# A change to a kernel

A Trainium2 kernel in raw Bass. Each change is traced through the code before it is run; then its result is given, and at the end why.

## The inputs

From the reference program:

~~~python
D_MODEL = 1024
BATCH = 1
SEQ = 512
DEPTH = 1
D_MIX = D_MODEL
ATTN_WIDTH = D_MIX // 2
HEAD_DIM = 64
N_HEADS = ATTN_WIDTH // HEAD_DIM
CONV_WIDTH = D_MIX - ATTN_WIDTH
CONV_GROUPS = CONV_WIDTH // HEAD_DIM
CONV_K = 31
D_IN = 3 * ATTN_WIDTH + N_HEADS + 2 * CONV_WIDTH
D_FF = int(math.ceil((8 * D_MODEL / 3) / 256) * 256)
Q_BLOCK = 128
N_MOD = 6
EPS = 1e-6
DEPTH_2 = 2
N_A_LAYERS = DEPTH_2 // 2
N_B_LAYERS = DEPTH_2 - N_A_LAYERS
M_EXPAND = 2
M_D_INNER = M_EXPAND * D_MODEL
M_HEADDIM = 64
M_HEADS = M_D_INNER // M_HEADDIM
M_GROUPS = 4
M_D_STATE = 128
M_D_CONV = 4
M_CHUNK = 128
M_CONV_DIM = M_D_INNER + 2 * M_GROUPS * M_D_STATE
M_IN_DIM = 2 * M_D_INNER + 2 * M_GROUPS * M_D_STATE + M_HEADS
SB_HEAD_DIM = 64
SB_HEADS = D_MODEL // SB_HEAD_DIM
SB_WIDTH = SB_HEADS * SB_HEAD_DIM
SB_BLOCK = 128
_drawn_inputs = setup_inputs
def setup_inputs(seed=0):
    out = dict(first_inputs(seed))
    for name, value in second_inputs(seed + 1).items():
        if name != "x":
            out[name + "_2"] = value
    return out
def setup_inputs(seed=0):
    import zlib
    import numpy as np
    out = dict(_drawn_inputs(seed))
    spreads = {}
    factors = {'conv_b': 8.0,
     'conv_ln_g': 3.706,
     'conv_ln_b': 8.0,
     'mix_pre_g': 2.847,
     'mix_post_g': 3.576,
     'ffn_pre_g': 2.721,
     'ffn_post_g': 4.053,
     'ada_b': 3.491,
     'ada_b_2': 4.789,
     'norm_g_2': 2.669,
     'm_conv_b_2': 8.0,
     'm_d_2': 11.914,
     'm_norm_g_2': 4.145,
     'kv_ada_b_2': 8.0,
     'kv_norm_g_2': 8.0}
    for name, (base, spread) in spreads.items():
        noise = np.random.default_rng([zlib.crc32(name.encode()), seed]).standard_normal(out[name].shape)
        drawn = base * np.exp(spread * noise) if base else spread * noise
        out[name] = __import__('jax').numpy.asarray(drawn.astype(out[name].dtype))
    for name, factor in factors.items():
        out[name] = (out[name] * factor).astype(out[name].dtype)
    return out
~~~

## The kernel

This version passes the check below. Parts that the changes do not touch are left out, as marked.

~~~python
from contextlib import ExitStack
import numpy as np
import concourse.bass as bass
from concourse import mybir
F32 = mybir.dt.float32
F32R = mybir.dt.float32r
ALU = mybir.AluOpType
ACT = mybir.ActivationFunctionType
AX = mybir.AxisListType
P = 128
S = 512
TB = S // P
D = 1024
KT = D // P
EPS = 1e-6
NEG = -1.0e30
AW = D // 2
HD = 64
H1 = AW // HD
CT = AW // P
CK = 31
DFF = 2816
FT = DFF // P
MI = 2 * D
MT = MI // P
MH = MI // HD
MG = 4
MN = 128
XT = (MI + 2 * MG * MN) // P
MK = 4
H2 = D // HD
SEGS = [("conv", CT), ("q1", AW // 256), ("k1", AW // 256), ("v1", AW // 256), ("wo", KT // 2),
        ("ffn_in", FT), ("ffn_out", FT // 2), ("xbc", XT // 2), ("z", MT // 2), ("m_out", MT // 2),
        ("k2", KT // 2), ("v2", KT // 2), ("q2", KT // 2), ("z2", KT // 2), ("sb_out", KT // 2)]
FIRST = {}
NPAN = 0
for _name, _n in SEGS:
    FIRST[_name] = NPAN
    NPAN += _n
COUNT = dict(SEGS)
MOD = dict(sh1=0, sc1=8, g1=16, sh2=24, sc2=32, g2=40, msh=48, msc=56, mg=64, kvsh=72, kvsc=80, ssh=88,
           ssc=96, sg=104)
NMOD = 112
NADA = NMOD // 2
ADA_C2 = 24
ADA_FIRST = 10
ADA_OWN = 8
VEC = {}
NVEC = 0
for _name, _n in [("c", KT), ("c2", KT), ("ada_b", NMOD), ("mix_pre", KT), ("mix_post", KT), ("ffn_pre", KT),
                  ("ffn_post", KT), ("conv_w", CT * CK), ("conv_b", CT), ("ln_g", CT), ("ln_b", CT),
                  ("norm2", 2 * KT), ("mconv_w", XT * MK), ("mconv_b", XT), ("m_norm", MT), ("m_d", MT),
                  ("kv_norm", KT), ("final", KT), ("b_f", 1), ("dt_bias", 1), ("a_log", 1)]:
    VEC[_name] = (NVEC, _n)
    NVEC += _n
CST = dict(ident=0, upper=1, neg_after=2, neg_from=3, ones=4)
def at(c, i):
    return c + 2 * i
def pairs(e, n, body):
    if n // 2 >= 2:
        with e.Fori(0, n // 2) as i:
            for u in range(2):
                body(i, u)
    else:
        for i in range(n // 2):
            for u in range(2):
                body(i, u)
    if n % 2:
        body(n // 2, 0)
def build(nc, x_in, panels, ada, vecs, cst, w_f, w_dt, x_kept, ac_rows, out):
    ctx = ExitStack()
    with ctx:
        def sem(name):
            return ctx.enter_context(nc.semaphore(name))
        def sbuf(scope, name, shape, dt=F32):
            return scope.enter_context(nc.sbuf_tensor(name, shape, dt))
# ... lines 77 to 81 left out
        hhi = sbuf(ctx, "hhi", [P, KT, S], F32R)
        hlo = sbuf(ctx, "hlo", [P, KT, S], F32R)
# ... lines 84 to 86 left out
        ada_raw = sbuf(ctx, "ada_raw", [P, 2, KT, 256])
# ... lines 88 to 91 left out
        cs = sbuf(ctx, "cs", [P, 2, KT])
# ... lines 93 to 95 left out
        ps = ctx.enter_context(nc.psum_tensor("ps", [P, 8, S], F32))
        MODB = 4
        ident = consts[:, CST["ident"], :]
        ones = consts[:, CST["ones"], :]
        ident_r = exact[:, CST["ident"], :]
        def v(name, i=None, n=None):
            a, w = VEC[name]
            if i is None:
                return vec[:, a:a + w]
            return vec[:, a + i:a + i + (n or 1)]
# ... lines 106 to 110 left out
        panels_used = sem("panels_used")
        pair_free = [sem("pair_free0"), sem("pair_free1")]
        ada_landed = [sem("ada_landed0"), sem("ada_landed1")]
# ... lines 114 to 116 left out
        acc_ready = sem("acc_ready")
        mod_done = sem("mod_done")
# ... lines 119 to 125 left out
        def load_panel(e, c, i):
            if c + (0 if isinstance(i, int) else 0) >= 2 or not isinstance(i, int):
                e.wait_ge(lo_split, at(c - 1, i))
            e.dma_start(raw[:, c % 2, :, :].rearrange("p t n -> p (t n)"),
                        panels[at(c, i)]).then_inc(w_landed[c % 2], 16)
        def load_ada(e, c, i):
            if c >= ADA_OWN + 2:
                e.wait_ge(acc_ready, at(c - 1, i))
            e.dma_start(ada_raw[:, c % 2, :, :].rearrange("p k n -> p (k n)"),
                        ada[at(c, i)]).then_inc(ada_landed[c % 2], 16)
        def split_hi(e, c, i):
            e.wait_ge(w_landed[c % 2], (c // 2 + i + 1) * 16)
            if c >= 2 or not isinstance(i, int):
                e.wait_ge(panels_used, at(c - 1, i))
            e.activation(whi[:, c % 2, :, :], raw[:, c % 2, :, :], ACT.Copy).then_inc(hi_split, 1)
        def split_lo(e, c, i):
            e.wait_ge(hi_split, at(c + 1, i))
            e.tensor_tensor(wlo[:, c % 2, :, :], raw[:, c % 2, :, :], whi[:, c % 2, :, :].bitcast(F32),
                            ALU.subtract).then_inc(lo_split, 1)
        def ada_reduce(e, c, i, sums=None):
            e.wait_ge(ada_landed[c % 2], (c // 2 + i + 1 - ADA_OWN // 2) * 16)
            which = 0 if c < ADA_C2 else 1
            e.tensor_tensor(ada_raw[:, c % 2, :, :], ada_raw[:, c % 2, :, :],
                            cs[:, which, :].unsqueeze(2).to_broadcast([P, KT, 256]),
                            ALU.mult).then_inc(ada_mul, 1)
            for width, before, done in ((4, ada_mul, ada_add), (2, ada_add, ada_add2), (1, ada_add2, acc_ready)):
                e.wait_ge(before, at(c + 1 - ADA_FIRST, i))
                if width == 1 and sums is None:
                    e.wait_ge(mod_done, at(c - 1, i))
                part = ada_raw[:, c % 2, 0:width, :]
                e.tensor_tensor((ada_acc[:, c % 2, :] if sums is None else sums).unsqueeze(1) if width == 1 else part, part,
                                ada_raw[:, c % 2, width:2 * width, :], ALU.add).then_inc(done, 1)
        def ada_columns(e, c, i):
            e.wait_ge(acc_ready, at(c + 1, i))
            for b in range(2):
                col = c * 2 + i * 4 + b
# ... lines 162 to 167 stand in the diff
            e.tensor_tensor(mod[:, lo:hi], ps[:, bank, lo:hi], v("ada_b")[:, lo:hi], ALU.add).then_inc(mod_read, 1)
        PASSES = ((whi, 0), (whi, 1), (wlo, 0))
        def in_panel(e, c, qc, i, src, by_token):
            e.wait_ge(lo_split, at(c + 1, i))
            e.wait_ge(pair_free[qc % 2], qc // 2 + 1 + i)
            for b in range(TB if by_token else 2):
                for k in range(KT):
                    for n, (w, part) in enumerate(PASSES):
                        flags = dict(start=(k == 0 and n == 0), stop=(k == KT - 1 and n == 2))
                        if by_token:
                            o = ps[:, 2 * (qc % 2) + b // 2, (b % 2) * 256:(b % 2) * 256 + 256]
                            mm = e.matmul(o, src[part][:, k, b * P:(b + 1) * P],
                                          w[:, c % 2, 2 * k:2 * k + 2, :], **flags)
                        else:
                            mm = e.matmul(ps[:, 2 * (qc % 2) + b, :], w[:, c % 2, 2 * k + b, :],
                                          src[part][:, k, :], **flags)
            mm.then_inc(panels_used, 1)
        def out_projection(e, name, parts, ready=None):
            c0, n = FIRST[name], COUNT[name]
            per = n // len(parts)
            def panel(c, i, src, k0, first, last):
                e.wait_ge(lo_split, at(c + 1, i))
# ... lines 190 to 197 left out
                mm.then_inc(panels_used, 1)
            for s, src in enumerate(parts):
                lo = 1 if s == 0 else 0
                hi = per - 1 if s == len(parts) - 1 else per
# ... lines 202 to 218 left out
        def stream(e, name, *, load=False, hi=False, lo=False, keep_last=0):
            c0, n = FIRST[name], COUNT[name]
            def step(i, u):
                if load:
                    load_panel(e, c0 + u + 4, i)
                if hi:
                    split_hi(e, c0 + u + 2, i)
                if lo:
                    split_lo(e, c0 + u + 2, i)
            ahead = 4 if load else 2
            whole = min(n, NPAN - ahead - c0)
            if whole == n:
                pairs(e, n - keep_last, step)
            else:
                for k in range(whole):
                    step(k // 2, k % 2)
        def out_block(name, parts):
            with nc.Block() as block:
                @block.sync
                def _(sp):
                    stream(sp, name, load=True, keep_last=1)
                @block.scalar
                def _(act):
                    act.activation(warm[:], ones[:, 0:1], ACT.Sqrt)
                    stream(act, name, hi=True, keep_last=1)
                @block.vector
                def _(dve):
                    stream(dve, name, lo=True, keep_last=1)
                @block.tensor
                def _(pe):
                    out_projection(pe, name, parts)
# ... lines 250 to 252 left out
        warm = sbuf(ctx, "warm", [P, 1])
        ORDER = [7, 6, 0, 1, 2, 3, 4, 5]
        def boundary(post, gate, targets, final=False, mods=None, room=None, panel=None, count=1, split=True,
# ... lines 256 to 263 left out
            with ExitStack() as tmp:
# ... lines 265 to 274 left out
                with nc.Block() as block:
                    if split and panel:
                        @block.sync
                        def _(sp):
                            load_panel(sp, panel[0] + 3, 0)
# ... lines 280 to 301 left out
                    def _(pe):
                        for s in norms:
# ... lines 304 to 310 left out
                            for j in range(KT):
                                pe.wait_ge(*n_("sq_ready", (KT if s and normed else 0) + j + 1))
                                pe.matmul(ps[:, bank, :], ones, sq[:, j % 3, :], start=j == 0,
                                          stop=j == KT - 1).then_inc(N["ss_used"], 1)
                            if late and s == 0:
                                a0, a1, sums = late
                                pe.wait_ge(*n_("std_ready", 1))
                                pe.wait_ge(acc_ready, a1)
# ... lines 319 to 325 stand in the diff
                            c, qc = panel
                            pe.wait_ge(pair_free[qc % 2], qc // 2 + 1)
                            pe.wait_ge(lo_split, c + 1)
# ... lines 329 to 339 left out
                            mm.then_inc(panels_used, 1)
                            for r in range(1, count):
                                in_panel(pe, c + r, qc + r, 0, (thi, tlo), False)
                    @block.vector
                    def _(dve):
                        if mods:
                            read_mod(dve, *mods)
                            dve.wait_ge(mod_read, read_counts[mods])
                        if normed:
                            dve.tensor_tensor(coef[:, 0, :], v(post), m(gate), ALU.mult).then_inc(N["coef_ready"], 1)
                        def target_coefs():
                            for t, (gain, sc, sh, thi, tlo) in enumerate(targets):
                                dve.scalar_tensor_tensor(out=coef[:, 1 + t, :], in0=m(sc), scalar=1.0, in1=gain,
                                                         op0=ALU.add, op1=ALU.mult).then_inc(N["coef_ready"], 1)
# ... lines 354 to 396 left out
                        for t, (gain, sc, sh, thi, tlo) in enumerate(targets):
                            if not t:
                                dve.wait_ge(*n_("coef_ready", normed + nt))
                            def lo(k):
                                n = t * KT + k
                                dve.wait_ge(*n_("hi_ready", n + 1))
                                dve.scalar_tensor_tensor(out=tlo[:, k, :], in0=h0[:, k % 2, :],
                                                         scalar=m(sh)[:, k:k + 1], in1=thi[:, k, :].bitcast(F32),
                                                         op0=ALU.add, op1=ALU.subtract).then_inc(N["lo_ready"], 1)
# ... lines 406 to 415 left out
                    if normed:
                        @block.gpsimd
                        def _(pool):
                            for j in range(0, KT, 2):
                                k = ORDER[j]
                                pool.wait_ge(*n_("scaled", j + 1))
                                pool.tensor_tensor(x[:, k, :], x[:, k, :], y[:, k, :],
                                                   ALU.add).then_inc(N["x_new0"], 1)
                    if final:
                        @block.sync
                        def _(sp):
                            for k in range(KT):
                                sp.wait_ge(*n_("out_ready", k + 1))
                                sp.dma_start(out[k], y[:, k, :]).then_inc(N["out_stored"], 16)
                            sp.wait_ge(N["out_stored"], 16 * KT)
            for name, n in (("y_kept", normed), ("sq_ready", KT * len(norms)), ("ss_used", KT * len(norms)),
                            ("std_ready", len(norms)), ("rs_ready", len(norms)), ("scaled", KT * normed), ("x_new0", KT // 2 * fresh),
# ... lines 433 to 439 stand in the diff
            dve.wait_ge(ws_ready, base + 2)
            dve.tensor_copy(whi_s[:, :, 0:n], raw_s[:, :, 0:n]).then_inc(ws_ready, 1)
            dve.wait_ge(ws_ready, base + 3)
            dve.tensor_tensor(wlo_s[:, :, 0:n], raw_s[:, :, 0:n], whi_s[:, :, 0:n].bitcast(F32),
                              ALU.subtract).then_inc(ws_ready, 1)
        def small_projection(pe, whi_s, wlo_s, ready):
            pe.wait_ge(ws_ready, ready)
            for k in range(KT):
                for n, (w, part) in enumerate(((whi_s, hhi), (whi_s, hlo), (wlo_s, hhi))):
# ... lines 449 to 483 left out
        with ExitStack() as seg:
# ... lines 485 to 519 left out
                def _(act):
                    act.wait_ge(setup, 32)
                    act.activation(cs[:].rearrange("p a b -> p (a b)"), vec[:, 0:2 * KT],
                                   ACT.Silu).then_inc(ada_chain, 1)
                    act.activation(exact[:], consts[:, 0:4, :], ACT.Copy)
                    act.wait_ge(x_landed, 16)
                    for k in range(KT):
                        if k >= 3:
                            act.wait_ge(xss, k - 2)
                        act.activation(xsq[:, k % 3, :], x[:, k, :], ACT.Square).then_inc(xsq_ready, 1)
                    act.wait_ge(xss, KT)
                    act.wait_ge(pair_free[0], 1)
                    act.activation(rs0[:], ps[:, 0, :], ACT.Sqrt, bias=eps[:, 0:1], scale=1.0 / D).then_inc(x_std, 1)
                    split_hi(act, 0, 0)
                    split_hi(act, 1, 0)
                @block.gpsimd
                def _(pool):
                    pool.wait_ge(ada_chain, 1)
                    for c in range(ADA_FIRST):
                        if BY[c] == "P":
                            pool.wait_ge(*landed(c))
                            pool.tensor_tensor(landing(c), landing(c),
                                               cs[:, 0, :].unsqueeze(2).to_broadcast([P, KT, 256]),
                                               ALU.mult).then_inc(first_mul, 1)
# ... lines 544 to 599 left out
            boundary("none", None, [(v("mix_pre"), "sc1", "sh1", hhi, hlo)], mods=(0, ADA_FIRST),
                     panel=(0, 0), split=False, given=rs0[:])
        with ExitStack() as kept:
            macc = sbuf(kept, "macc", [P, 8, 256])
            with ExitStack() as seg:
# ... lines 605 to 615 left out
                sel = sbuf(seg, "sel", [P, H1], F32R)
# ... lines 617 to 622 left out
                ncum = lsq[0:H1, 2, :]
# ... lines 624 to 628 left out
                A = {k: sem("a1_" + k) for k in ("tap", "sel", "lf", "nc_hi", "nc", "qkhi", "hfree",
# ... lines 630 to 633 left out
                a0, w0 = ADA_FIRST, FIRST["wo"]
                DENSE = 7
                scale = HD ** -0.5
                units = [divmod(n, TB) for n in range(NU)]
                PLACE = {4: 4, 5: 6, 6: 8, 7: 5, 8: 7, 9: 9}
# ... lines 639 to 646 stand in the diff
                    j = min(at_hand, key=lambda j: ((j, left[j] - 1) in TAPS[-1:], left[j]))
                    TAPS.append((j, left[j]))
                    left[j] += 1
                TAP_NO = {jt: n for n, jt in enumerate(TAPS)}
                def conv_taps(dve, n0, n1):
                    for n in range(n0, min(n1, len(TAPS))):
                        j, tap = TAPS[n]
                        w = v("conv_w", j * CK + tap)
                        src = u[:, j, tap:tap + S]
                        if tap == 0:
                            dve.tensor_scalar(cv[:, j, :], src, w, v("conv_b", j), ALU.mult,
                                              ALU.add).then_inc(A["tap"], 1)
                        else:
                            dve.wait_ge(A["tap"], TAP_NO[j, tap - 1] + 1)
                            dve.scalar_tensor_tensor(out=cv[:, j, :], in0=src, scalar=w, in1=cv[:, j, :],
                                                     op0=ALU.mult, op1=ALU.add).then_inc(A["tap"], 1)
                with nc.Block() as block:
# ... lines 664 to 670 stand in the diff
                                load_ada(sp, j, 0)
                            else:
                                sp.wait_ge(lo_split, j - 1)
                                sp.dma_start(raw[:, j % 2, :, :].rearrange("p t n -> p (t n)"),
# ... lines 675 to 683 stand in the diff
                    def _(pe):
                        for c in range(1, DENSE):
# ... lines 686 to 693 stand in the diff
                            nw = max(nk, 2 * P)
                            if n == 0:
                                pe.wait_ge(pair_free[0], 4)
                                pe.wait_ge(pair_free[1], 4)
                                pe.wait_ge(A["nc"], 2)
                                pe.wait_ge(A["sel"], 3)
# ... lines 700 to 743 left out
                        def project(m):
                            H, r = divmod(m, KT)
                            name, c, b = HALVES[H]
                            if r == 0:
# ... lines 748 to 751 left out
                                else:
                                    pe.wait_ge(pair_free[0], 5)
# ... lines 754 to 765 left out
                            if r == KT - 1:
                                mm.then_inc(A["half"], 1)
                                if b == 1:
                                    pe.sem_inc(panels_used, 1)
# ... lines 770 to 776 left out
                        def mean():
                            pe.wait_ge(A["tap"], len(TAPS))
                            pe.wait_ge(mod_read, read_counts[(10, 12)])
                            for j in range(CT):
                                mm = pe.matmul(ps[:, 4, :], ones, cv[:, j, :], start=j == 0, stop=j == CT - 1)
                            mm.then_inc(A["mean"], 1)
                        def variance():
                            pe.wait_ge(A["centred"], CT)
                            for j in range(CT):
                                pe.wait_ge(A["sq"], j + 1)
                                mm = pe.matmul(ps[:, 4, :], ones, lsq[:, j, :], start=j == 0, stop=j == CT - 1)
# ... lines 788 to 793 stand in the diff
                                for _ in range(half):
                                    project(m)
                                    m += 1
# ... lines 797 to 838 left out
                    def _(act):
                        for s in range(DENSE):
                            pair = s % 2
# ... lines 842 to 912 left out
                        act.activation(lrs[:], ps[:, 4, :], ACT.Sqrt, bias=eps[:, 0:1], scale=1.0 / AW).then_inc(A["std"], 1)
                        split_hi(act, w0 + 2, 0)
                        act.wait_ge(panels_used, 10)
                        for j in range(CT):
                            act.wait_ge(A["scaled"], j + 1)
                            act.activation(lsq[:, j, :], cv[:, j, :], ACT.Silu, bias=v("ln_b", j)).then_inc(A["silu"], 1)
                            act.wait_ge(A["silu"], j + 1)
                            act.activation(hhi[:, CT + j, :], lsq[:, j, :], ACT.Copy).then_inc(A["chi"], 1)
                        act.activation(warm[:], ones[:, 0:1], ACT.Sqrt)
                        for r in range(3, 5):
                            split_hi(act, w0 + r, 0)
                    @block.vector
# ... lines 925 to 935 stand in the diff
                        for s in range(DENSE):
                            pair = s % 2
                            bank = ps[:, 2 * pair:2 * pair + 2, :]
                            if s < 4:
                                dve.wait_ge(sg_ready, s + 1)
                                ins = dve.tensor_tensor(u[:, s, CK - 1:], ps[:, 2 * pair, :], sg[:, pair, :], ALU.mult)
                                ins.then_inc(pair_free[pair], 1)
                                dve.wait_ge(pair_free[pair], s // 2 + 2)
                                if s == 0:
                                    dve.wait_ge(pad_ready, 1)
                            elif s == 4:
                                dve.wait_ge(A["qkhi"], 1)
                                dve.scalar_tensor_tensor(out=qlo[:, 0:2, :], in0=bank, scalar=scale,
                                                         in1=qhi[:, 0:2, :].bitcast(F32), op0=ALU.mult,
                                                         op1=ALU.subtract).then_inc(pair_free[pair], 1)
                            elif s == 5:
                                dve.wait_ge(A["qkhi"], 2)
                                dve.tensor_tensor(klo[:, 0:2, :], bank, khi[:, 0:2, :].bitcast(F32),
                                                  ALU.subtract).then_inc(pair_free[pair], 1)
# ... lines 955 to 957 left out
                            if s == 4:
# ... lines 959 to 968 left out
                                dve.tensor_tensor_scan(ncum, ones[0:H1, 0:1].to_broadcast([H1, S]), nlf, 0.0,
                                                       ALU.mult, ALU.add).then_inc(A["lf"], 1)
# ... lines 971 to 994 left out
                        for n in range(NU + 4):
# ... lines 996 to 1011 left out
                            if n == NU:
                                dve.wait_ge(A["mean"], 1)
                                for j in range(CT):
                                    dve.scalar_tensor_tensor(out=cv[:, j, :], in0=ps[:, 4, :], scalar=-1.0 / AW,
                                                             in1=cv[:, j, :], op0=ALU.mult,
                                                             op1=ALU.add).then_inc(A["centred"], 1)
                        assert done_taps >= len(TAPS)
# ... lines 1019 to 1024 left out
                        split_lo(dve, w0 + 2, 0)
                        for j in range(CT):
                            dve.wait_ge(A["chi"], j + 1)
                            dve.tensor_tensor(hlo[:, CT + j, :], lsq[:, j, :], hhi[:, CT + j, :].bitcast(F32),
                                              ALU.subtract).then_inc(A["clo"], 1)
                        for r in range(3, 5):
                            split_lo(dve, w0 + r, 0)
# ... lines 1032 to 1088 stand in the diff
            assert MH * TB == P
            dtq = sbuf(seg, "dtq", [P, P])
            acq = sbuf(seg, "acq", [P, P])
            state = sbuf(seg, "state", [P, MG, MI // MG])
            dt_seq = sem("dt_seq")
            rows_stored = sem("rows_stored")
# ... lines 1095 to 1101 stand in the diff
                wd_lo = sbuf(tmp, "wd_lo", [P, KT, P], F32R)
                dtt = sbuf(tmp, "dtt", [P, 4, P])
                one_row = sbuf(tmp, "one_row2", [P, P])
# ... lines 1105 to 1107 left out
                xs_ready = sem("xs_ready")
                with nc.Block() as block:
                    @block.sync
# ... lines 1111 to 1127 stand in the diff
                        def step(i, r):
                            pair = (q0 + r) % 2
                            act.wait_ge(panels_used, at(c0 + r + 1, i))
                            for b in range(2):
# ... lines 1132 to 1134 left out
                                act.activation(xbc[:, bass.ds(t, 1), :], ps[:, 2 * pair + b, :], ACT.Identity,
                                               bias=vec[:, bass.ds(bc, 1)],
                                               scale=vec[:, bass.ds(wc, 1)]).then_inc(tap0, 1)
                            split_hi(act, c0 + r + 2, i)
                            act.wait_ge(taps, 6 * r + 6 + i * 12)
                            for half in (1, 0):
                                both = xbc[:, bass.ds(2 * r + i * 4, 2), half * 256:half * 256 + 256]
                                act.activation(both, both, ACT.Silu).then_inc(xs_ready, 1)
                        pairs(act, 4, step)
# ... lines 1144 to 1146 left out
                    def _(dve):
# ... lines 1148 to 1150 left out
                        def step(i, r):
                            pair = (q0 + r) % 2
                            for s in range(1, MK):
                                for b in range(2):
# ... lines 1155 to 1160 left out
                                    ins = dve.scalar_tensor_tensor(
                                        out=xbc[:, bass.ds(t, 1), s:S], in0=ps[:, 2 * pair + b, 0:S - s],
                                        scalar=vec[:, bass.ds(wc, 1)], in1=xbc[:, bass.ds(t, 1), s:S],
                                        op0=ALU.mult, op1=ALU.add)
                                    ins.then_inc(taps, 1)
                            dve.wait_ge(taps, 6 * r + 6 + i * 12)
                            dve.sem_inc(pair_free[pair], 1)
                            split_lo(dve, c0 + r + 2, i)
                        pairs(dve, 4, step)
# ... lines 1170 to 1172 left out
                        dve.tensor_tensor(dtq[:], dtt[:, 2, :], dtt[:, 1, :], ALU.add).then_inc(dt_seq, 1)
                        dve.tensor_scalar(aneg[:, 1:2], aneg[:, 0:1], -1.0, None, ALU.mult).then_inc(dt_seq, 1)
                        dve.wait_ge(dt_seq, 4)
                        dve.tensor_scalar(dtt[:, 3, :], dtq[:], aneg[:, 1:2], None, ALU.mult).then_inc(dt_seq, 1)
                        dve.wait_ge(dt_seq, 5)
# ... lines 1178 to 1194 stand in the diff
            NN = TB * NB
            c0, q0, cm = FIRST["z"], 44, FIRST["m_out"]
            IN_LAYING = [4, 4, 4, 0]
# ... lines 1198 to 1220 left out
            def lo_part(dve, g):
                for t in range(4 * g, 4 * g + 4):
                    hi, lo = hi_lo(t)
                    dve.wait_ge(G["hi"], t + 1)
                    dve.tensor_tensor(lo, xbc[:, t, :], hi.bitcast(F32), ALU.subtract).then_inc(G["lo"], 1)
# ... lines 1226 to 1229 left out
            with ExitStack() as tmp:
# ... lines 1231 to 1251 left out
                with nc.Block() as block:
# ... lines 1253 to 1271 left out
                    def _(pe):
# ... lines 1273 to 1361 left out
                        def m_panel(k):
# ... lines 1363 to 1368 left out
                            for j in range(4):
                                parts = hi_lo(4 * g + j)
# ... lines 1371 to 1384 left out
                    def _(act):
# ... lines 1386 to 1389 left out
                        def take_z(p):
                            pair = (q0 + p) % 2
# ... lines 1392 to 1457 left out
                    def _(pool):
                        for n in range(NN):
                            c, b = n // NB, n % NB
                            pool.wait_ge(M["dec"], n + 1)
                            pool.wait_ge(M["cbm"], c + 1)
                            pool.tensor_tensor(dec[:, n % 2, :, :], dec[:, n % 2, :, :],
                                               cb[:, b // 2, :].unsqueeze(1).to_broadcast([P, HB, P]),
                                               ALU.mult).then_inc(M["mat"], 1)
# ... lines 1466 to 1556 left out
        with ExitStack() as seg:
# ... lines 1558 to 1569 left out
            c0, q0 = FIRST["k2"], 52
# ... lines 1571 to 1590 left out
            with nc.Block() as block:
                @block.sync
                def _(sp):
                    for r in range(2):
                        load_ada(sp, NADA - 2 + r, 0)
                    for j in range(4, 6):
                        sp.wait_ge(lo_split, c0 + j - 1)
                        sp.dma_start(raw[:, (c0 + j) % 2, :, :].rearrange("p t n -> p (t n)"),
                                     panels[place(j)]).then_inc(w_landed[(c0 + j) % 2], 16)
                    sp.dma_start(x_kept, x[:]).then_inc(x_stored, 16)
                    for j in range(6, 20):
                        sp.wait_ge(lo_split, c0 + j - 1)
                        sp.dma_start(raw[:, (c0 + j) % 2, :, :].rearrange("p t n -> p (t n)"),
                                     panels[place(j)]).then_inc(w_landed[(c0 + j) % 2], 16)
                    sp.wait_ge(B["t_done"], NU)
                    sp.wait_ge(B["olo"], KT)
                    sp.dma_start(x[:], x_kept).then_inc(x_back, 16)
                @block.gpsimd
                def _(pool):
                    for r in range(2):
                        ada_reduce(pool, NADA - 2 + r, 0)
                    for n in range(NU):
                        nk = (n % TB + 1) * P
                        pool.wait_ge(B["rest"], n + 1)
                        pool.tensor_tensor(sig[:, n % 3, :, 0:nk], sig[:, n % 3, :, 0:nk],
                                           rest[:, n % 2, :, S - nk + 1:S + 1], ALU.mult).then_inc(B["am"], 1)
                @block.tensor
                def _(pe):
# ... lines 1619 to 1667 left out
                    def project(n, kt):
                        mh, r = divmod(n, STEPS)
                        name, i, b, c = half_of(mh)
                        if r == 0 and kt == 0:
                            if b == 0:
                                pe.wait_ge(lo_split, c + 1)
                            if mh >= 2:
                                before, ib, _, _ = half_of(mh - 2)
# ... lines 1676 to 1749 left out
                def _(act):
                    for j in range(9):
                        pair = (q0 + j) % 2
# ... lines 1753 to 1809 left out
                def _(dve):
                    dve.memset(zero[:], 0.0).then_inc(B["zero"], 1)
                    dve.memset(rest[:, :, :, S:S + 1], 1.0).then_inc(B["zero"], 1)
                    for j in range(9):
                        pair = (q0 + j) % 2
# ... lines 1815 to 1892 left out
def kernel(**inputs):
# ... lines 1894 to 1916 left out
    vectors = dict(
# ... lines 1918 to 1921 left out
        norm2=_tiles(g["norm_g_2"]),
# ... lines 1923 to 1949 left out
~~~

## The check

Each version is built for the chip and then run in the instruction-level simulator with its race detector on. The run must end, and the outputs must be finite and agree with the reference within bounds. A version can fail by a data race, a semaphore race, a deadlock, NaN or inf, wrong values, a read of memory that it has not written, or a refusal by the build. The simulator fills memory that was never written with NaN and refuses most reads of bytes that still belong to an earlier tile.

## Change 1, to the kernel above

~~~diff
--- before.py
+++ after.py
@@ -162,6 +162,15 @@
                 mm = e.matmul(ps[:, MODB, col:col + 1] if isinstance(i, int) else ps[:, MODB, bass.ds(col, 1)],
                               ada_acc[:, c % 2, b * P:(b + 1) * P], ones[:, 0:1], start=True, stop=True)
             mm.then_inc(mod_done, 1)
+        def ada_direct(e, c):
+            e.wait_ge(ada_landed[c % 2], (c // 2 + 1 - ADA_OWN // 2) * 16)
+            which = 0 if c < ADA_C2 else 1
+            for b in range(2):
+                for k in range(KT):
+                    mm = e.matmul(ps[:, MODB, 2 * c + b:2 * c + b + 1], ada_raw[:, c % 2, k, b * P:(b + 1) * P],
+                                  cs[:, which, k:k + 1], start=k == 0, stop=k == KT - 1)
+            mm.then_inc(mod_done, 1)
+            e.sem_inc(acc_ready, 1)
         def read_mod(e, a0, a1, bank=MODB):
             e.wait_ge(mod_done, a1)
             lo, hi = 2 * a0, 2 * a1
@@ -319,7 +328,7 @@
                                 for a in range(a0, a1):
                                     for b in range(2):
                                         mm = pe.matmul(ps[:, 7, 2 * a + b:2 * a + b + 1],
-                                                       sums[:, a - a0, b * P:(b + 1) * P], ones[:, 0:1], start=True,
+                                                       sums(a)[:, b * P:(b + 1) * P], ones[:, 0:1], start=True,
                                                        stop=True)
                                     mm.then_inc(mod_done, 1)
                         if panel:
@@ -433,7 +442,7 @@
                             ("x_new1", KT // 2 * fresh), ("h0_ready", KT * nt), ("hi_ready", KT * nt),
                             ("lo_ready", KT * nt), ("coef_ready", nt + normed)):
                 done[name] += n
-        read_counts = {(0, ADA_FIRST): 1, (10, 12): 2, (12, 20): 3, (20, 42): 4, (42, 54): 5, (54, 56): 6}
+        read_counts = {(0, ADA_FIRST): 1, (10, 12): 2, (12, 20): 3, (20, 41): 4, (41, 54): 5, (54, 56): 6}
         def split_small(dve, whi_s, wlo_s, raw_s, n, base):
             for w in (whi_s, wlo_s):
                 dve.memset(w[:].bitcast(F32), 0.0).then_inc(ws_ready, 1)
@@ -639,8 +648,8 @@
                 HALVES = (("q", 7, 0), ("k", 8, 0), ("q", 7, 1), ("k", 8, 1), ("v", 9, 0), ("v", 9, 1))
                 PIECES = [4] * 8 + [5, 5, 6] + [0] * (NU - 11)
                 HALF_AT = {2: 0, 4: 1, 6: 2, 8: 3, 10: 4, 11: 5}
-                DENSE_TAPS = [10, 10, 10, 8, 4, 9, 10]
-                UNIT_TAPS = [4, 5] * 4 + [6] * 3 + [3] * 3 + [0] * 2
+                DENSE_TAPS = [11, 11, 11, 9, 5, 10, 11]
+                UNIT_TAPS = [4, 5] * 4 + [5] * 4 + [0] * 4
                 TAPS, left = [], {j: 0 for j in range(CT)}
                 for n in range(CT * CK):
                     at_hand = [j for j in left if left[j] < CK and n >= sum(DENSE_TAPS[:j])]
@@ -664,7 +673,7 @@
                     @block.sync
                     def _(sp):
                         sp.dma_start(wf_raw[:].rearrange("p k n -> p (k n)"), w_f).then_inc(small_landed, 16)
-                        order = ["w4", "a12", "w5", "a13", "w6", "w7", "w8", "w9", "w10", "w11", "w12", "a14", "w13", "a15",
+                        order = ["w4", "w5", "w6", "w7", "w8", "w9", "w10", "a12", "a13", "w11", "w12", "a14", "w13", "a15",
                                  "a16", "a17", "a18", "w14", "a19", "a20", "w15", "a21", "w16"]
                         for kind, j in ((one[0], int(one[1:])) for one in order):
                             if kind == "a":
@@ -675,9 +684,12 @@
                                              panels[PLACE.get(j, j)]).then_inc(w_landed[j % 2], 16)
                     @block.gpsimd
                     def _(pool):
-                        for r in range(2):
-                            ada_reduce(pool, a0 + r, 0)
-                        pool.wait_ge(A["tap"], len(TAPS) - 16)
+                        pool.tensor_tensor(sel[:], ident[:, 0:H1], ident[:, 32:32 + H1], ALU.add).then_inc(A["sel"], 1)
+                        for r in (2, 3):
+                            pool.wait_ge(A["sel"], r - 1)
+                            pool.tensor_tensor(sel[:], sel[:].bitcast(F32), ident[:, 32 * r:32 * r + H1],
+                                               ALU.add).then_inc(A["sel"], 1)
+                        pool.wait_ge(A["tap"], len(TAPS))
                         for r in range(2, 10):
                             ada_reduce(pool, a0 + r, 0, macc[:, r - 2, :])
                     @block.tensor
@@ -686,8 +698,6 @@
                             in_panel(pe, c, c, 0, (hhi, hlo), c == 6)
                             if c == 2:
                                 small_projection(pe, wf_hi, wf_lo, 4)
-                            if c in (3, 4):
-                                ada_columns(pe, a0 + c - 3, 0)
                         def logits(n):
                             t, qb = units[n]
                             nk = (qb + 1) * P
@@ -788,6 +798,8 @@
                             mm.then_inc(A["var"], 1)
                         m = 0
                         for n in range(NU + 3):
+                            if n < 2:
+                                ada_direct(pe, a0 + n)
                             if n < NU:
                                 logits(n)
                                 half = (PIECES[n] + 1) // 2
@@ -925,11 +937,6 @@
                     def _(dve):
                         dve.memset(u[:, :, 0:CK - 1], 0.0).then_inc(pad_ready, 1)
                         dve.memset(ncx[:].bitcast(F32), 0.0).then_inc(pad_ready, 1)
-                        dve.tensor_tensor(sel[:], ident[:, 0:H1], ident[:, 32:32 + H1], ALU.add).then_inc(A["sel"], 1)
-                        for r in (2, 3):
-                            dve.wait_ge(A["sel"], r - 1)
-                            dve.tensor_tensor(sel[:], sel[:].bitcast(F32), ident[:, 32 * r:32 * r + H1],
-                                              ALU.add).then_inc(A["sel"], 1)
                         dve.wait_ge(small_landed, 16)
                         split_small(dve, wf_hi, wf_lo, wf_raw, H1, 0)
                         done_taps = 0
@@ -1032,57 +1039,85 @@
                         dve.sem_inc(pair_free[0], 1)
                         dve.sem_inc(pair_free[1], 2)
             boundary("mix_post", "g1", [(v("ffn_pre"), "sc2", "sh2", hhi, hlo)], panel=(FIRST["ffn_in"], 10),
-                     late=(12, 20, macc))
-        with ExitStack() as seg:
-            fhi = sbuf(seg, "fhi", [P, FT, S], F32R)
-            flo = sbuf(seg, "flo", [P, FT, S], F32R)
-            fg = sbuf(seg, "fg", [P, 2, S])
-            g_ready = sem("g_ready")
-            prod_ready = sem("prod_ready")
-            fhi_ready = sem("fhi_ready")
-            flo_ready = sem("flo_ready")
-            c0, q0, a0 = FIRST["ffn_in"], 10, 20
-            parts = [(0, ADA_C2 - a0), (ADA_C2 - a0, FT)]
-            with nc.Block() as block:
-                @block.sync
-                def _(sp):
-                    pairs(sp, FT, lambda i, r: (load_panel(sp, c0 + r + 4, i), load_ada(sp, a0 + r + 2, i)))
-                @block.gpsimd
-                def _(pool):
-                    for lo, hi in parts:
-                        pairs(pool, hi - lo, lambda i, r, lo=lo: ada_reduce(pool, a0 + lo + r, i))
-                @block.scalar
-                def _(act):
-                    def step(i, r):
-                        pair = (q0 + r) % 2
-                        act.wait_ge(panels_used, at(c0 + r + 1, i))
-                        act.activation(fg[:, pair, :], ps[:, 2 * pair, :], ACT.Silu).then_inc(g_ready, 1)
-                        split_hi(act, c0 + r + 2, i)
-                    pairs(act, FT, step)
-                @block.vector
-                def _(dve):
-                    def step(i, r):
-                        pair = (q0 + r) % 2
-                        t = r + i * 2
-                        dve.wait_ge(g_ready, at(r + 1, i))
-                        dve.tensor_tensor(fg[:, pair, :], ps[:, 2 * pair + 1, :], fg[:, pair, :],
-                                          ALU.mult).then_inc(prod_ready, 1)
-                        dve.wait_ge(prod_ready, at(r + 1, i))
-                        dve.tensor_copy(fhi[:, bass.ds(t, 1), :], fg[:, pair, :]).then_inc(fhi_ready, 1)
-                        dve.wait_ge(fhi_ready, at(r + 1, i))
-                        dve.tensor_tensor(flo[:, bass.ds(t, 1), :], fg[:, pair, :],
-                                          fhi[:, bass.ds(t, 1), :].bitcast(F32),
-                                          ALU.subtract).then_inc(pair_free[pair], 1)
-                        split_lo(dve, c0 + r + 2, i)
-                    pairs(dve, FT, step)
-                    read_mod(dve, 20, 42)
-                @block.tensor
-                def _(pe):
-                    pairs(pe, FT - 1, lambda i, r: (in_panel(pe, c0 + 1 + r, q0 + 1 + r, i, (hhi, hlo), False),
-                                                    ada_columns(pe, a0 + r, i)))
-                    ada_columns(pe, a0 + FT - 1, 0)
-            out_block("ffn_out", [(fhi, flo)])
-        boundary("ffn_post", "g2", [(v("norm2", 0, KT), "msc", "msh", hhi, hlo)], panel=(FIRST["xbc"], 32))
+                     late=(12, 20, lambda a: macc[:, a - 12, :]))
+        with ExitStack() as kept:
+            macc2 = sbuf(kept, "macc2", [P, 9, 256])
+            fg = sbuf(kept, "fg", [P, 2, S])
+            def sums(a):
+                if a < 50:
+                    return macc2[:, a - 41, :]
+                return fg[:, (a - 50) // 2, (a % 2) * 256:(a % 2) * 256 + 256]
+            with ExitStack() as seg:
+                fhi = sbuf(seg, "fhi", [P, FT, S], F32R)
+                flo = sbuf(seg, "flo", [P, FT, S], F32R)
+                g_ready = sem("g_ready")
+                prod_ready = sem("prod_ready")
+                fhi_ready = sem("fhi_ready")
+                flo_ready = sem("flo_ready")
+                c0, q0, a0 = FIRST["ffn_in"], 10, 20
+                parts = [(0, ADA_C2 - a0), (ADA_C2 - a0, FT - 1)]
+                with nc.Block() as block:
+                    @block.sync
+                    def _(sp):
+                        pairs(sp, FT - 1, lambda i, r: (load_panel(sp, c0 + r + 4, i), load_ada(sp, a0 + r + 2, i)))
+                        load_panel(sp, c0 + 5, (FT - 2) // 2)
+                    @block.gpsimd
+                    def _(pool):
+                        for lo, hi in parts:
+                            pairs(pool, hi - lo, lambda i, r, lo=lo: ada_reduce(pool, a0 + lo + r, i))
+                    @block.scalar
+                    def _(act):
+                        def step(i, r):
+                            pair = (q0 + r) % 2
+                            act.wait_ge(panels_used, at(c0 + r + 1, i))
+                            act.activation(fg[:, pair, :], ps[:, 2 * pair, :], ACT.Silu).then_inc(g_ready, 1)
+                            split_hi(act, c0 + r + 2, i)
+                        pairs(act, FT, step)
+                    @block.vector
+                    def _(dve):
+                        def step(i, r):
+                            pair = (q0 + r) % 2
+                            t = r + i * 2
+                            dve.wait_ge(g_ready, at(r + 1, i))
+                            dve.tensor_tensor(fg[:, pair, :], ps[:, 2 * pair + 1, :], fg[:, pair, :],
+                                              ALU.mult).then_inc(prod_ready, 1)
+                            dve.wait_ge(prod_ready, at(r + 1, i))
+                            dve.tensor_copy(fhi[:, bass.ds(t, 1), :], fg[:, pair, :]).then_inc(fhi_ready, 1)
+                            dve.wait_ge(fhi_ready, at(r + 1, i))
+                            dve.tensor_tensor(flo[:, bass.ds(t, 1), :], fg[:, pair, :],
+                                              fhi[:, bass.ds(t, 1), :].bitcast(F32),
+                                              ALU.subtract).then_inc(pair_free[pair], 1)
+                            split_lo(dve, c0 + r + 2, i)
+                        pairs(dve, FT, step)
+                        read_mod(dve, 20, 41)
+                    @block.tensor
+                    def _(pe):
+                        pairs(pe, FT - 1, lambda i, r: (in_panel(pe, c0 + 1 + r, q0 + 1 + r, i, (hhi, hlo), False),
+                                                        ada_columns(pe, a0 + r, i)))
+                c0 = FIRST["ffn_out"]
+                with nc.Block() as block:
+                    @block.sync
+                    def _(sp):
+                        for k in range(COUNT["ffn_out"] - 1):
+                            load_panel(sp, c0 + k + 4, 0)
+                            load_ada(sp, 43 + k, 0)
+                        load_ada(sp, 53, 0)
+                    @block.gpsimd
+                    def _(pool):
+                        for a in range(41, 54):
+                            ada_reduce(pool, a, 0, sums(a))
+                    @block.scalar
+                    def _(act):
+                        act.activation(warm[:], ones[:, 0:1], ACT.Sqrt)
+                        stream(act, "ffn_out", hi=True, keep_last=1)
+                    @block.vector
+                    def _(dve):
+                        stream(dve, "ffn_out", lo=True, keep_last=1)
+                    @block.tensor
+                    def _(pe):
+                        out_projection(pe, "ffn_out", [(fhi, flo)])
+            boundary("ffn_post", "g2", [(v("norm2", 0, KT), "msc", "msh", hhi, hlo)], panel=(FIRST["xbc"], 32),
+                     late=(41, 54, sums))
         with ExitStack() as seg:
             xbc, _, y2lo = shared_sbuf(seg, ("xbc", [P, XT, S], F32),
                                        [("y_place", [P, MT, S], F32), ("y2lo", [P, XT - MT, S], F32R)])
@@ -1095,7 +1130,7 @@
             x_stored = sem("x_stored")
             x_back = sem("x_back")
             G = {k: sem("g_" + k) for k in ("z", "gated", "sq", "ss", "std", "rs", "scaled", "hi", "lo")}
-            c0, q0, a0 = FIRST["xbc"], 32, 42
+            c0, q0 = FIRST["xbc"], 32
             with ExitStack() as tmp:
                 wd_raw = sbuf(tmp, "wd_raw", [P, KT, MH])
                 wd_hi = sbuf(tmp, "wd_hi", [P, KT, P], F32R)
@@ -1111,17 +1146,11 @@
                     def _(sp):
                         sp.dma_start(wd_raw[:].rearrange("p k n -> p (k n)"), w_dt).then_inc(small_landed, 16)
                         sp.dma_start(x_kept, x[:]).then_inc(x_stored, 16)
-                        pairs(sp, XT // 2 - 2, lambda i, r: (load_panel(sp, c0 + r + 4, i),
-                                                             load_ada(sp, a0 + r + 2, i)))
-                        for r in range(2):
-                            load_panel(sp, c0 + r + 4, XT // 4 - 1)
+                        pairs(sp, XT // 2, lambda i, r: load_panel(sp, c0 + r + 4, i))
                         sp.wait_ge(dt_seq, 6)
                         for c in range(TB):
                             sp.dma_start(ac_rows[:, c * P:(c + 1) * P],
                                          acq[c * MH:(c + 1) * MH, :]).then_inc(rows_stored, 16)
-                    @block.gpsimd
-                    def _(pool):
-                        pairs(pool, XT // 2, lambda i, r: ada_reduce(pool, a0 + r, i))
                     @block.scalar
                     def _(act):
                         act.activation(aneg[:, 0:1], v("a_log"), ACT.Exp).then_inc(dt_seq, 1)
@@ -1178,17 +1207,14 @@
                         dve.tensor_tensor_scan(acq[:], one_row[:], dtt[:, 3, :], 0.0, ALU.mult,
                                                ALU.add).then_inc(dt_seq, 1)
                         pairs(dve, XT // 2 - 4, lambda i, r: step(i, r + 4))
-                        read_mod(dve, 42, 54)
                     @block.tensor
                     def _(pe):
                         def step(i, r):
                             in_panel(pe, c0 + 1 + r, q0 + 1 + r, i, (hhi, hlo), False)
-                            ada_columns(pe, a0 + r, i)
                         step(0, 0)
                         step(0, 1)
                         small_projection(pe, wd_hi, wd_lo, 8)
                         pairs(pe, XT // 2 - 3, lambda i, r: step(i, 2 + r))
-                        ada_columns(pe, a0 + XT // 2 - 1, 0)
             GH = MH // MG
             HB = 4
             NB = MH // HB
~~~

### Trace

1. Hunks in order, without judgement.
 - 162: new `ada_direct`. It touches `ada_raw`, `cs`, PSUM bank 4, `ada_landed`, `mod_done` and `acc_ready`.
 - 319: `sums` becomes a function.
 - 433: `read_counts` keys become (20,41) and (41,54).
 - 639: tap schedules.
 - 664: SP load order; a12 and a13 move after w10.
 - 675: Pool builds `sel`, waits for every tap, and no longer calls `ada_reduce` on chunks 10 and 11.
 - 686 and 788: PE drops `ada_columns(10)` and `(11)` and calls `ada_direct(pe, a0 + n)` for n = 0 and 1.
 - 925: the DVE `sel` build is removed.
 - 1032: `macc2` is added, `fg` moves to an outer scope, chunks 41 to 53 are reduced during ffn_out and the late columns are taken in the boundary.
 - 1095 to 1178: the ada work leaves the xbc segment.

2. `ada_direct`, arithmetic. For c=10 the wait is `ada_landed[0] >= (5+1-4)*16 = 32`; for c=11 it is `ada_landed[1] >= 32`. The removed `ada_reduce` used the same expression with i=0, so the chunks are the same. Each column is a sum over 8 matmuls with K=128 of `ada_raw[:, c%2, k, b*128...]` against `cs[:, 0, k:k+1]`, with `start=k == 0`. That equals multiply, tree add and a ones product. Columns 20 to 23 lie in bank 4. The two groups of a chunk run one after the other, so the second start clears bits of a group that is already finished. Operands are SBUF fp32 and the output is PSUM. This closes.

3. Is `e.sem_inc(acc_ready, 1)` a completion signal? It follows `mm.then_inc(mod_done, 1)` with no wait. The Trainium skill (PSUM page) warns that an increment on a sequencer-only instruction can fire while the matmul is in flight. SP's `load_ada(sp, 12, 0)` waits `acc_ready >= 11` and then overwrites slot 0. `project` has the same shape: `mm.then_inc(A["half"], 1)` then `pe.sem_inc(panels_used, 1)`, which gates `split_hi` over `whi`. Whether the builder's `sem_inc` waits for the engine is not printed. This stays a possible race.

4. Counts on `acc_ready`: PE raises it to 11 and 12, then Pool is to raise it from 13. Could Pool's chunk 12 run before PE's chunk 11? Pool needs `A["tap"]` at 124 first, and the last taps are spread over units up to n=11, after PE passes n=1 in a normal run. No wrong meeting is shown.

5. The intermediate semaphores of `ada_reduce`. Its lines are unchanged: the multiply does `.then_inc(ada_mul, 1)`, then `e.wait_ge(before, at(c + 1 - ADA_FIRST, i))` for `ada_mul`, `ada_add` and `ada_add2`. `ADA_FIRST` is still 10.
 - Before the change: c=10 raised `ada_mul` to 1 and waited for 1; c=11 waited for 2; c=12 waited for 3.
 - After: chunks 10 and 11 go through `ada_direct`, which increments only `mod_done` and `acc_ready`. The first `ada_reduce` is c=12, from `for r in range(2, 10): ada_reduce(pool, a0 + r, 0, macc[:, r - 2, :])`. Its multiply raises `ada_mul` to 1, then it waits `ada_mul >= 12+1-10 = 3`.

6. Does anything else supply the two missing counts? The printed first-chunk Pool code increments `first_mul`, not `ada_mul`. If earlier code had raised `ada_mul` by two, the old c=10 wait for 1 would have been met before its own multiply, leaving that multiply unordered with the add. Pool is in order and the next multiply lies behind the wait. No printed line raises `ada_mul` in between, and the diff adds none. Pool therefore stops for ever at chunk 12, provided it gets there.

7. Who else stops? SP's order has `a14` after w12: `load_ada(sp, 14, 0)` waits `acc_ready >= 13`, which only the reduce of 12 can give. w13 follows a14 on SP, so it never loads. ACT's `split_hi(act, w0 + r, 0)` with r=3 wants panel 13, since w0 = 4+2+2+2 = 10, and never starts. DVE's `split_lo` for 13 waits behind it. The block cannot end.

8. Does anything stop earlier? `a12` waits `acc_ready >= 11`, given before `logits(0)`; `a13` waits 12, given at n=1. The place of `read_mod(dve, 10, 12)` is left out, so whether DVE waits for `mod_done >= 12` before work that PE needs at n=0 cannot be tested. If it did, that would also be a hang.

9. Taps: 11+11+11+9+5+10+11 = 68 and 4·9+4·5 = 56, total 124 = 4·31. `done_taps` can reach 124. Closed.

10. `sel` on Pool: SBUF operands, `A["sel"]` waits 1 and 2 between the passes, and PE waits `A["sel"] >= 3` before `logits(0)`. `ident` is read on partitions in place. Closed.

11. Space in the ffn segment, in bytes. Known or implied: fhi and flo 90112, hhi and hlo 32768, x 16384, raw 16384, whi and wlo 32768, ada_raw 16384, ada_acc 2048, consts 2560, exact 2048, vec about 1932, mod 448, fg 4096, macc2 9216. The total is 227148 against 229376. The same sum without macc2 is 217932 and builds, so a 208 KiB cap does not apply. The remaining 2228, less whatever DMA scratch is reserved, must hold the left-out small tensors, several of whose sizes are hidden; a refusal is possible but not shown.

12. Chunk ranges later: ffn reduces and columns 20 to 40 (21 chunks), loads reach 42; ffn_out loads 43 to 52 and then 53, and reduces 41 to 53. `sums` maps 41 to 49 into nine rows and 50 to 53 into the four halves of `fg`, which is free after the ffn block. `read_counts` agrees with these bounds. Closed, though never reached.

13. Weighing. The certain fault is step 5: the reduce of chunk 12 waits for 3 on a semaphore that can only hold 1, on every schedule. The `sem_inc` ordering and the space margin are only possible faults. The forecast is a hang in the attention block.

Verdict before the run: it deadlocks (chance of passing: 3 in 100).

### Result

The version failed with a data race.

~~~text
RaceCondition: Single-core race (core 0)
WRITE(ada_raw) without proper synchronization with prior op READ(ada_raw) which is PE instruction #437, but this WRITE is only synchronized with PE instructions through #436. The current op is SDMA packets on HWDGE queue of SP (qSPDynamicHW) engines 0,1,2,3,4,5,6,7,8,9,10,11,12,13,14,15 (#27 on engine 0).
Prior Instruction I-918 :  PE Matmult wait:S[ada_landed0]>=32 out=[dt.float32@ps_set+2068:[[4096, 128], [1, 1]]] in=[dt.float32@cs_set:[[16, 128], [1, 1]], dt.float32@ada_raw_set:[[4096, 128], [1, 128]]] start_tensor_calc=True stop_tensor_calc=False tile_size=(128, 128) tile_position=(0, 0) 
Current Instruction I-439 :  SP DMACopy wait:S[acc_ready]>=11 out=[dt.float32@ada_raw_set:[[4096, 128], [1, 2048]]] in=[dt.float32@ada_set+3145728:[[2048, 128], [1, 2048]]] queue=qSPDynamicHW mode=Copy oob_is_err=True cce_op=AluOpType.bypass single_packet=False ant_dge_precooked=True  update:S[ada_landed0]+=16
~~~

## Trying a fix

Step 3's possible race is the message's: SP's write of `ada_raw` after `acc_ready>=11` is ordered only through PE #436, not matmul #437. PE must wait for its own `mod_done` before `sem_inc`. Step 5's count fault is still ahead: `ada_reduce` waits must drop by two.

~~~diff
--- before.py
+++ after.py
@@ -150,5 +150,5 @@
                             ALU.mult).then_inc(ada_mul, 1)
             for width, before, done in ((4, ada_mul, ada_add), (2, ada_add, ada_add2), (1, ada_add2, acc_ready)):
-                e.wait_ge(before, at(c + 1 - ADA_FIRST, i))
+                e.wait_ge(before, at(c - 1 - ADA_FIRST, i))
                 if width == 1 and sums is None:
                     e.wait_ge(mod_done, at(c - 1, i))
@@ -171,4 +171,5 @@
                                   cs[:, which, k:k + 1], start=k == 0, stop=k == KT - 1)
             mm.then_inc(mod_done, 1)
+            e.wait_ge(mod_done, c + 1)
             e.sem_inc(acc_ready, 1)
         def read_mod(e, a0, a1, bank=MODB):
~~~

`mod_done` reaches 11 and 12 with the last matmuls of chunks 10 and 11, so `acc_ready` rises only after their reads. Chunk 12 then waits for 1 on `ada_mul`, and later chunks count on from there. No memory is added. The remaining risk is left-out code: the place of `read_mod(dve, 10, 12)`, or an ordering of Pool's increments of `acc_ready` after PE's. Both seem likely to hold. Chance of passing: 77 in 100.

The patched version passed the check.

The pass shows both edits working together: the `mod_done` wait cures the race, and the reduces run through to chunk 55. Neither hunk was tested alone, the hang of step 5 was never run, and the patched version was not run on a chip. PE now holds `logits(0)` and `logits(1)` until its `ada_direct` matmuls are done. The wait on PE is not the only cure: a `mod_done` wait on SP before the loads of chunks 12 and 13 alone would order them too. Before the load of chunk 14 a wait for chunk 12's `mod_done` would hang, since that count is raised only in the later boundary with `late=(12, 20, ...)`.

## Why change 1 failed

An increment on a sequencer-only instruction does not by itself signal completion, as the Trainium skill's PSUM page states; it has to sit on the producing instruction, on a later engine instruction that completes after it or on a drain, or follow a drain or a wait for the producer's completion. Before the change `acc_ready` came from the last add of `ada_reduce`, which had consumed the slot. The second rule: a wait computed from an index must count only the chunks that raise its semaphore, unless something else supplies the missing counts.

On a chip the load could replace weights still being read; the page makes that a real hazard.

The trace in hindsight. Step 3 quoted the faulty line and cited the right warning, then closed with "This stays a possible race" because the builder's `sem_inc` was not printed. It leaned on `project`, whose `pe.sem_inc(panels_used, 1)` has the same shape; that line's protection is not printed, though its last matmul also increments `A["half"]`. The cited page already settles that the increment does not signal completion, and `load_ada` shows no other wait on the matmuls.

Step 13 then ranked a hang above it. The load of chunk 12 is released by `ada_direct` for chunk 10, at n=0. Pool's chunk 12 starts only after that load and after all 124 taps, so the race is met first.

Step 5's arithmetic holds, though its hang was not run. In the patched version the first wait is 12-1-10 = 1. Since that version passes, the doubts in steps 8 and 11 close.

To carry over. When a change moves a buffer's last reader to the tensor engine, check that the increment freeing the buffer is attached to the last matmul, to a later one or to a drain, or follows a drain or a wait for that matmul's completion, or that the engine overwriting the buffer waits for that completion itself, since a bare `sem_inc` after it does not signal completion. Then place each fault in execution order before ranking a later hang above an earlier race.
